# A change to a kernel

A Trainium2 kernel in Tile. Each change is traced through the code before it is run; then its result is given, and at the end why.

## The inputs

From the reference program:

~~~python
D_MODEL = 2048
BATCH = 1
SEQ = 128
DEPTH = 1
DEC_BATCH = 1
DEC_SEQ = 512
PAST_LEN = 256
GRID_W = 64
N_HEADS_A = 8
HEAD_K = 128
HEAD_V = 128
WIDTH_A = N_HEADS_A * HEAD_V
N_GROUPS_B = 8
GROUP_C = 128
WIDTH_B = N_GROUPS_B * GROUP_C
MIX_WIDTH = WIDTH_A + WIDTH_B
SGU_CHUNK = 128
DELTA_CHUNK = 64
SHORT_CONV = 5
FFN_CONV = 3
D_FF = 5632
N_MOD = 6
EPS = 1e-6
QK_WIDTH = N_HEADS_A * HEAD_K
QKV_WIDTH = 2 * QK_WIDTH + WIDTH_A
IN_OFFSETS = (QKV_WIDTH, QKV_WIDTH + WIDTH_A, QKV_WIDTH + WIDTH_A + 2 * N_HEADS_A,
              QKV_WIDTH + WIDTH_A + 4 * N_HEADS_A, QKV_WIDTH + WIDTH_A + 4 * N_HEADS_A + WIDTH_B)
P_IN = QKV_WIDTH + WIDTH_A + 4 * N_HEADS_A + 2 * WIDTH_B
kernel_name = "hybrid_gdn_gmlp_flow_step"
_first_inputs = setup_inputs
_narrow_inputs = setup_inputs
~~~

The reference program's inputs, by name, type and shape:

~~~text
x_prompt: float32 [1, 128, 2048]
x_sample: float32 [1, 512, 2048]
state_fwd: float32 [1, 1, 8, 128, 128]
state_bwd: float32 [1, 1, 8, 128, 128]
c: float32 [1, 2048]
c_ctx: float32 [2048]
w_ada: float32 [1, 2048, 12288]
b_ada: float32 [1, 12288]
norm1_w: float32 [1, 2048]
w_in: float32 [1, 2048, 6176]
conv_a_w: float32 [1, 1, 5, 3072]
a_log: float32 [1, 2, 8]
dt_bias: float32 [1, 2, 8]
gdn_norm_w: float32 [1, 128]
sgu_norm_w: float32 [1, 1024]
sgu_w: float32 [1, 8, 128, 128]
sgu_b: float32 [1, 8, 128]
w_out: float32 [1, 2048, 2048]
norm2_w: float32 [1, 2048]
w_up: float32 [1, 2048, 11264]
ffn_conv_w: float32 [1, 3, 3, 11264]
ffn_conv_b: float32 [1, 11264]
w_down: float32 [1, 5632, 2048]
final_norm_w: float32 [2048]
~~~

## The kernel

This version passes the check below. Parts that the changes do not touch are left out, as marked.

~~~python
from contextlib import ExitStack
import concourse.bass as bass
import concourse.tile as tile
from concourse import mybir
from concourse._compat import with_exitstack
F32 = mybir.dt.float32
F32R = mybir.dt.float32r
AF = mybir.ActivationFunctionType
ALU = mybir.AluOpType
PSUM = bass.MemoryType.PSUM
DRAM = bass.MemoryType.DRAM
D = 2048
KD = 16
TL, TC = 512, 128
T = TL + TC
HALF = 320
H = 8
NF = 44
EPS = 1e-6
CTX_OFF = 516
CONV_LEN = 644
ROWS, GW = 8, 64
NPAR = 5
SVAT = (1, 3, 5)
LOG = False
PACK = (("ident", 128), ("b_ada", 6 * KD), ("n1w", KD), ("n2w", KD), ("fnw", KD), ("dmask", 256), ("a_log", 16),
        ("dt_bias", 16), ("i16", 16), ("rmask", 2), ("lv", 32), ("nl32", 32), ("i32", 32), ("conv_a", 120),
        ("gdn_w", 1), ("sgu_nw", 8))
class Light:
    def __init__(self, gen, deps=(), lat=0.0):
        self.gen, self.deps, self.lat = gen, deps, lat
        self.ready, self.done = None, None
class Weave:
    def __init__(self):
        self.t = 0.0
        self.lights = []
        self.busy, self.used = {}, {}
    def charge(self, e, cost):
        self.busy[e] = max(self.busy.get(e, 0.0), self.t) + cost
        self.used[e] = cost
    def add(self, gen, deps=(), lat=0.0):
        x = Light(gen, deps, lat)
        self.lights.append(x)
        return x
    def _ready(self, x):
        if x.ready is None:
            if any(d.done is None for d in x.deps):
                return None
            x.ready = max([self.t if not x.deps else 0.0] + [d.done for d in x.deps]) + x.lat
        return x.ready
    def _advance(self, x):
        try:
            self.used = {}
            pe, lat = next(x.gen)
            self.t += pe
            x.ready = self.t
            for e, cost in self.used.items():
                if pe:
                    self.busy[e] = max(self.busy[e], self.t + 0.2 + cost)
                x.ready = max(x.ready, self.busy[e])
            x.ready += lat
        except StopIteration:
            x.done = self.t
            self.lights.remove(x)
    def poll(self):
        again = True
        while again:
            again = False
            for x in self.lights:
                r = self._ready(x)
                if r is not None and r <= self.t:
                    self._advance(x)
                    again = True
                    break
    def heavy(self, cost):
        self.t += cost
        self.poll()
    def finish(self, *xs):
        t0 = self.t
        while any(x.done is None for x in xs):
            rs = [(self._ready(x), n) for n, x in enumerate(self.lights)]
            r, n = min((r, n) for r, n in rs if r is not None)
            self.t = max(self.t, r)
            self._advance(self.lights[n])
        if LOG and self.t > t0 + 0.5:
            print(f"forced: {t0:.1f} -> {self.t:.1f}")
class Engine:
    def __init__(self, eng, wv, fixed, rate):
        self.eng, self.wv, self.fixed, self.rate = eng, wv, fixed, rate
    def __getattr__(self, name):
        f = getattr(self.eng, name)
        def call(**kw):
            n = 1
            for a in (kw["in_"] if name == "tensor_reduce" else kw["out"]).shape[1:]:
                n *= a
            self.wv.charge(self, self.fixed + n / self.rate)
            return f(**kw)
        return call
class Mark:
    def __init__(self, done=None):
        self.done = done
@with_exitstack
def hybrid_step_kernel(ctx: ExitStack, tc: tile.TileContext, i, o):
    nc = tc.nc
    wv = Weave()
    V, S = Engine(nc.vector, wv, 0.07, 960.0), Engine(nc.scalar, wv, 0.17, 1400.0)
    G, PE, SY = nc.gpsimd, nc.tensor, nc.sync
    ctx.enter_context(tc.manual_schedule())
    const = ctx.enter_context(tc.tile_pool(name="const", bufs=1))
    actp = ctx.enter_context(tc.tile_pool(name="act", bufs=16))
    wp = ctx.enter_context(tc.tile_pool(name="w", bufs=3))
    dram = ctx.enter_context(tc.tile_pool(name="dram", bufs=1, space=DRAM))
    psA = ctx.enter_context(tc.tile_pool(name="psA", bufs=2, space=PSUM))
    ps1 = ExitStack()
    psG = ps1.enter_context(tc.tile_pool(name="psG", bufs=3, space=PSUM))
    psB = ps1.enter_context(tc.tile_pool(name="psB", bufs=1, space=PSUM))
    def gbank():
        return psG.tile([128, 512], F32, tag="g", name="g")
    def cload(name, shape):
        t = const.tile(shape, F32, name=name)
        SY.dma_start(out=t, in_=i[name])
        return t
    reqs = []
    def want(src, n):
        reqs.append((src, n))
    KP = 512
    for e in range(8):
        want(i["w_sv0"][e], KP)
        if e >= 3:
            want(i["w_h"][e - 3, 0], KP)
    for j in range(NPAR):
        want(i["w_h"][j, 1], KP)
    for m in range(NPAR, 32):
        for hf in range(2):
            want(i["w_h"][m, hf], KP)
        if m % 4 == 3 and m // 4 in SVAT:
            u = SVAT.index(m // 4)
            for pc in range(8):
                for ci in ((u,) if u < 2 else (0, 1)):
                    want(i["w_sv12"][ci, pc], 272)
    for nm, n in (("w_u", 8), ("w_out", KD)):
        for m in range(n):
            for hf in range(2):
                want(i[nm][m, hf], KP)
    for g in range(NF // 4):
        for n in range(4):
            for m in (2 * (4 * g + n), 2 * (4 * g + n) + 1):
                for hf in range(2):
                    want(i["w_up"][m, hf], KP)
            if n == 0 and g:
                for dp in range(8):
                    want(i["w_down"][g - 1, dp], KP)
    for dp in range(8):
        want(i["w_down"][NF // 4 - 1, dp], KP)
    raws, pieces = {}, {}
    nxt = {"raw": 0, "conv": 0, "use": 0}
    def load_to(r):
        while nxt["raw"] <= min(r, len(reqs) - 1):
            src, n = reqs[nxt["raw"]]
            raw = wp.tile([128, 1024], F32, tag="wraw", name="wraw")
            SY.dma_start(out=raw[:, :2 * n], in_=src)
            raws[nxt["raw"]] = raw
            nxt["raw"] += 1
    def conv_to(p):
        while nxt["conv"] <= min(p, 2 * len(reqs) - 1):
# ... lines 166 to 169 left out
            hi = wp.tile([128, KP], F32R, tag="whi", name="whi", bufs=4)
            lo = wp.tile([128, KP], F32R, tag="wlo", name="wlo", bufs=4)
# ... lines 172 to 176 left out
            nxt["conv"] += 1
    def piece():
        p = nxt["use"]
        nxt["use"] += 1
        conv_to(p + 2)
        load_to(p // 2 + 2)
        return pieces.pop(p)
    def new_act(k):
        return (actp.tile([128, T + 2], F32R, tag="ahi", name=f"ahi{k}"),
                actp.tile([128, T + 2], F32R, tag="alo", name=f"alo{k}"))
    def split(src, k):
        hi, lo = new_act(k)
        S.activation(out=hi[:, :T], in_=src, func=AF.Copy)
        V.tensor_tensor(out=lo[:, :T], in0=src, in1=hi[:, :T].bitcast(F32), op=ALU.subtract)
        return hi, lo
    def mm3(outs, wh, wl, xs, first, last, ext=0):
        for n, (a, b) in enumerate(((wl, xs[0]), (wh, xs[1]), (wh, xs[0]))):
            for hh in range(2):
                c = slice(hh * HALF, (hh + 1) * HALF + hh * ext)
                PE.matmul(out=outs[hh], lhsT=a, rhs=b[:, c], start=first and n == 0, stop=last and n == 2)
    def kprod(outs, acts, k0, k1, first, last, ext=0):
        for k in range(k0, k1):
            if k % 4 == 0:
                hi, lo = piece()
            c = slice(k % 4 * 128, (k % 4 + 1) * 128)
            mm3(outs, hi[:, c], lo[:, c], acts[k], first and k == k0, last and k == k1 - 1, ext)
            yield 0.82
    def pa_tile():
        pt = psA.tile([128, 2, 512], F32, tag="pA", name="pA")
        return pt, [pt[:, 0, :HALF], pt[:, 1, :HALF]]
    def proj(acts, k0=0, k1=KD, after=None):
        pt, outs = pa_tile()
        for k, c in enumerate(kprod(outs, acts, k0, k1, True, True), k0):
            wv.heavy(c)
            if after is not None:
                after(k)
        return pt
    c_pad = cload("c_pad", [128, KD, 32])
    S.activation(out=c_pad, in_=c_pad, func=AF.Silu)
    mods = const.tile([128, 6, KD, 2], F32, name="mods")
    scm = const.tile([128, 2, KD, 2], F32, name="scm")
    CH = [[(0, 2 * e), (0, 2 * e + 1), (1, 2 * e), (1, 2 * e + 1)] for e in range(8)]
# ... lines 219 to 224 left out
    def ada_load_to(p, pool, last):
        while acur["n"] <= min(p, last):
            n = acur["n"]
            w = pool.tile([128, 2, 512], F32, tag="wada", name="wada")
            SY.dma_start(out=w, in_=i["w_ada"][n // 8, n % 8].rearrange("p (a b) -> p a b", a=2))
            aw[n] = w
            acur["n"] += 1
    def ada_piece(pa, ch, pc):
        w = aw.pop(ch * 8 + pc)
        for a in range(2):
            k = pc * 2 + a
            r = 32 * (k % 4)
            PE.matmul(out=pa[r:r + 32, :], lhsT=c_pad[:, k, :], rhs=w[:, a, :],
                      start=k < 4, stop=k >= 12, skip_group_check=True)
    def ada_finish(pa, ch, pool):
        asb = pool.tile([128, 512], F32, tag="asb", name="asb")
        S.activation(out=asb, in_=pa, func=AF.Copy)
        def rest():
            pm = pa
            for q in range(4):
                PE.transpose(out=pm[:, q * 128:(q + 1) * 128], in_=asb[:, q * 128:(q + 1) * 128],
                             identity=cs["ident"])
            am = pool.tile([128, 4, 2], F32, tag="am", name="am")
            V.tensor_reduce(out=am, in_=pm.rearrange("p (q g r) -> p q r g", q=4, g=4)[:, :, 0:2, :],
                            axis=mybir.AxisListType.X, op=ALU.add)
            runs = [(0, 4)] if CH[ch][0][0] == CH[ch][3][0] else [(0, 2), (2, 4)]
            for a, b in runs:
                m, k0 = CH[ch][a]
                ks = slice(k0, k0 + b - a)
                sh = [128, b - a, 2]
                V.tensor_tensor(out=mods[:, m, ks, :],
                                in0=am[:, a:b, :],
                                in1=cs["b_ada"][:, m, ks].unsqueeze(2).to_broadcast(sh), op=ALU.add)
                if m in (1, 4):
                    nw = cs["n1w" if m == 1 else "n2w"]
                    V.scalar_tensor_tensor(out=scm[:, m // 4, ks, :], in0=mods[:, m, ks, :], scalar=1.0,
                                           in1=nw[:, ks].unsqueeze(2).to_broadcast(sh),
                                           op0=ALU.add, op1=ALU.mult)
        return rest
    def ada_light(ch0, ch1, pool, spool, gap):
        for ch in range(ch0, ch1):
            pa = psB.tile([128, 512], F32, tag="pa", name="pa")
            for pc in range(8):
                ada_load_to(ch * 8 + pc + 1, pool, ch1 * 8 - 1)
                ada_piece(pa, ch, pc)
                yield 0.43, gap
            rest = ada_finish(pa, ch, spool)
            yield 0.0, 1.5
            rest()
            yield 0.43, gap
    def bcast_row(cols, get):
        a, b = get(), get()
        for c in range(5):
            PE.matmul(out=a[:, c * 128:(c + 1) * 128] if c < 4 else b[:, :128],
                      lhsT=cols[:, c:c + 1].to_broadcast([128, 128]), rhs=cs["ident"],
                      start=True, stop=True)
        return a, b
    def col_sums(acc, get):
        ps = get()
        for c in range(5):
            PE.matmul(out=ps[:, c:c + 1], lhsT=acc[:, c * 128:(c + 1) * 128], rhs=cs["ones"][:, 0:1],
                      start=True, stop=True)
        return ps
    def rsqrt5(ps, scale, eps, pool):
        r = pool.tile([128, 5], F32, tag="rs", name="rs")
        V.tensor_scalar(out=r, in0=ps[:, 0:5], scalar1=scale, scalar2=eps, op0=ALU.mult, op1=ALU.add)
        r2 = pool.tile([128, 5], F32, tag="rs2", name="rs2")
        G.tensor_tensor(out=r2, in0=r, in1=cs["mhalf"][:, 0:5], op=ALU.pow)
        return r2
    def sumsq(acc, src, first, pool, tag="sq"):
        if first:
            S.activation(out=acc, in_=src, func=AF.Square)
        else:
            sq = pool.tile([128, T], F32, tag=tag, name="sq")
            S.activation(out=sq, in_=src, func=AF.Square)
            V.tensor_tensor(out=acc, in0=acc, in1=sq, op=ALU.add)
    svss = const.tile([128, 5, 3], F32, name="svss")
    rsv = const.tile([128, 5], F32, name="rsv")
    def sv_outs(n, get):
        a0, _ = pa_tile()
        a1, _ = pa_tile()
        g = get()
        return [a0[:, 0, :n], a0[:, 1, :n], a1[:, 0, :n], a1[:, 1, :n], g[:, :n]]
    def sv_k(outs, k, acts, wts, n):
        hi, lo = wts
        for t in range(5):
            tk = slice(t * 128, (t + 1) * 128)
            xh, xl = acts[k][0][:, tk], acts[k][1][:, tk]
            PE.matmul(out=outs[t], lhsT=xh, rhs=lo, start=k == 0, stop=False)
            PE.matmul(out=outs[t], lhsT=xh, rhs=hi, start=False, stop=False)
            PE.matmul(out=outs[t], lhsT=xl, rhs=hi, start=False, stop=k == KD - 1)
            yield 3 * n / 2400.0
    def sv_finish(outs, ci, col0, n, skip, get):
        for t in range(5):
            g = get()[:, :n]
            S.activation(out=g, in_=outs[t][:, skip:skip + n], func=AF.Gelu_apprx_tanh)
            G.dma_start(out=svd[:, t, col0:col0 + n], in_=g)
            S.activation(out=outs[t][:, skip:skip + n], in_=g, func=AF.Square, accum_out=svss[:, t, ci:ci + 1])
    mixd = dram.tile([KD, 128, T], F32, name="mixd")
    svd = dram.tile([128, 5, 1024], F32, name="svd")
    gcd = dram.tile([80, 128], F32, name="gcd")
    pard = dram.tile([NPAR, 128, 2, HALF], F32, name="pard")
    abr = const.tile([128, 5, 32], F32, name="abr")
    hs = []
    with tc.tile_pool(name="start", bufs=1) as sp, tc.tile_pool(name="start2", bufs=2) as sp2, \
            tc.tile_pool(name="start7", bufs=6) as sp7:
        xs, xq = [], []
        for q in range(4):
            t = sp.tile([128, 4, T], F32, name=f"xq{q}")
            SY.dma_start(out=t, in_=i["xT"][:, q * 4:(q + 1) * 4, :])
            xq.append(t)
        pk = const.tile([128, sum(n for _, n in PACK)], F32, name="pk")
# ... lines 337 to 345 left out
        for nm, v, n in (("ones", 1.0, 128), ("half", 0.5, 8), ("mhalf", -0.5, 8)):
            cs[nm] = const.tile([128, n], F32, name=nm)
            nc.vector.memset(cs[nm], v)
        acc = sp.tile([128, T], F32, name="acc")
# ... lines 350 to 353 left out
        pa0 = psB.tile([128, 512], F32, tag="pa", name="pa")
        for pc in range(2):
# ... lines 356 to 359 left out
        bcs = sp.tile([128, T], F32, name="bcs")
        V.tensor_copy(out=bcs[:, :TL], in_=bc[0])
        V.tensor_copy(out=bcs[:, TL:], in_=bc[1][:, :TC])
        for k in range(2):
            V.tensor_tensor(out=xs[k], in0=xs[k], in1=bcs, op=ALU.mult)
        def modulate_k(k):
            x = xs[k]
            if k > 1:
                V.tensor_tensor(out=x, in0=x, in1=bcs, op=ALU.mult)
            for seg, r in ((slice(0, TL), 0), (slice(TL, T), 1)):
                V.tensor_scalar(out=x[:, seg], in0=x[:, seg], scalar1=scm[:, 0, k, r:r + 1],
                                scalar2=mods[:, 0, k, r:r + 1], op0=ALU.mult, op1=ALU.add)
            hs.append(split(x, k))
        pend = []
        outs = None
        def half_tile(j):
            pt, po = pa_half()
            for _ in kprod(po, hs, 0, 8, True, True):
                yield
            par = wp.tile([128, 1024], F32, tag="wraw", name="par")[:, 0:T].rearrange("p (a b) -> p a b", a=2)
            for hh in range(2):
                S.activation(out=par[:, hh, :], in_=pt[hh][:, :HALF], func=AF.Copy)
            G.dma_start(out=pard[j], in_=par)
        def pa_half():
            pt = [gbank(), gbank()]
            return pt, [p[:, :HALF] for p in pt]
        gq = []
        def g0():
            gq.append(0)
            return xq[3].rearrange("p a b -> p (a b)")[:, 480 * len(gq) - 480:480 * len(gq)]
        def sv_stage(e):
            for a in range(2):
                wts = piece()
                for _ in sv_k(outs, 2 * e + a, hs, wts, KP):
                    yield
            if e == 7:
                for t in range(5):
                    V.tensor_copy(out=abr[:, t, :], in_=outs[t][:, 0:32])
                sv_finish(outs, 0, 0, 480, 32, g0)
            if e >= 3:
                yield from half_tile(e - 3)
        def work(n):
            for _ in range(n):
                while pend:
                    if next(pend[0], 1) is None:
                        break
                    pend.pop(0)
        for e in range(8):
            pa = psB.tile([128, 512], F32, tag="pa", name="pa") if e else pa0
            for pc in range(8):
                if e or pc > 1:
                    ada_load_to(e * 8 + pc + 4, sp7, 63)
                    ada_piece(pa, e, pc)
                if pc == 3 and e:
                    if outs is None:
                        outs = sv_outs(KP, gbank)
                    pend.append(sv_stage(e - 1))
                work(3)
            rest = ada_finish(pa, e, sp2)
            work(2)
            rest()
            modulate_k(2 * e)
            modulate_k(2 * e + 1)
        pend.append(sv_stage(7))
        for p in pend:
            for _ in p:
                pass
    gate = {}
    for nm in ("gc", "neg", "es", "egl", "beta"):
        gate[nm] = const.tile([128, 5, 2, H], F32, name=nm)
    dmask = cs["dmask"]
    def gates(gp):
        tri = hp.tile([128, 10, 128], F32, tag="DT", name="tri")[:, 0:4, :]
        G.dma_start(out=tri, in_=i["tri"])
        alog, dtb = cs["a_log"], cs["dt_bias"]
        yield 0.0, 0.0
        a = gp.tile([128, 5, 16], F32, name="a")
        V.tensor_tensor(out=a, in0=abr[:, :, 0:16], in1=dtb.unsqueeze(1).to_broadcast([128, 5, 16]),
                        op=ALU.add)
        e = gp.tile([128, 5, 16], F32, name="e")
        S.activation(out=e, in_=a, func=AF.Abs)
        S.activation(out=e, in_=e, func=AF.Exp, scale=-1.0)
        z = gp.tile([128, 5, 16], F32, name="z")
        V.tensor_scalar(out=z, in0=e, scalar1=2.0, scalar2=None, op0=ALU.add)
        V.reciprocal(out=z, in_=z)
        V.tensor_tensor(out=z, in0=z, in1=e, op=ALU.mult)
        z2 = gp.tile([128, 5, 16], F32, name="z2")
        V.tensor_tensor(out=z2, in0=z, in1=z, op=ALU.mult)
        p = gp.tile([128, 5, 16], F32, name="p")
        V.tensor_scalar(out=p, in0=z2, scalar1=1.0 / 17, scalar2=None, op0=ALU.mult)
        for n in (15, 13, 11, 9, 7, 5, 3):
            V.scalar_tensor_tensor(out=p, in0=p, scalar=1.0 / n, in1=z2, op0=ALU.add, op1=ALU.mult)
        V.scalar_tensor_tensor(out=p, in0=p, scalar=1.0, in1=z, op0=ALU.add, op1=ALU.mult)
        V.tensor_scalar(out=a, in0=a, scalar1=0.0, scalar2=None, op0=ALU.max)
        V.scalar_tensor_tensor(out=a, in0=p, scalar=2.0, in1=a, op0=ALU.mult, op1=ALU.add)
        S.activation(out=alog, in_=alog, func=AF.Exp)
        gl = gp.tile([128, 5, 2, H], F32, name="gl")
        V.scalar_tensor_tensor(out=gl.rearrange("p c d h -> p c (d h)"), in0=a, scalar=-1.0,
                               in1=alog.unsqueeze(1).to_broadcast([128, 5, 16]),
                               op0=ALU.mult, op1=ALU.mult)
        b = gate["beta"].rearrange("p c d h -> p c (d h)")
        S.activation(out=b, in_=abr[:, :, 16:32], func=AF.Exp, scale=-1.0)
        V.tensor_scalar(out=b, in0=b, scalar1=1.0, scalar2=None, op0=ALU.add)
        V.reciprocal(out=b, in_=b)
        yield 0.0, 9.0
        ps = gbank()
        pv = [ps[:, j * 80:(j + 1) * 80].rearrange("p (c d h) -> p c d h", c=5, d=2) for j in range(3)]
        for d in range(2):
            PE.matmul(out=pv[0][:, :, d, :], lhsT=tri[:, d, :], rhs=gl[:, :, d, :], start=True, stop=True)
            PE.matmul(out=pv[1][:, :, d, :], lhsT=tri[:, 2 + d, :], rhs=gl[:, :, d, :], start=True, stop=True)
        PE.matmul(out=pv[2], lhsT=cs["ones"], rhs=gl, start=True, stop=True)
        V.tensor_copy(out=gate["gc"], in_=pv[0])
        ghc = gp.tile([128, H, 5, 2], F32, name="ghc")
        for d in range(2):
            V.tensor_copy(out=ghc[:, :, :, d], in_=gate["gc"][:, :, d, :].rearrange("p c h -> p h c"))
        S.activation(out=gate["neg"], in_=pv[0], func=AF.Exp)
        V.tensor_scalar(out=gate["neg"], in0=gate["neg"], scalar1=-1.0, scalar2=None, op0=ALU.mult)
        S.activation(out=gate["es"], in_=pv[1], func=AF.Exp)
        S.activation(out=gate["egl"], in_=pv[2], func=AF.Exp)
        yield 1.1, 2.5
        pt = gbank()
        PE.transpose(out=pt[:80, :128], in_=ghc.rearrange("p h c d -> p (h c d)"), identity=cs["ident"])
        gr = hp.tile([128, 128], F32, tag="sqk", name="gr")[:80, :]
        V.tensor_copy(out=gr, in_=pt[:80, :128])
        G.dma_start(out=gcd, in_=gr)
        yield 0.1, 0.0
    hd = ExitStack()
    hp = hd.enter_context(tc.tile_pool(name="hd", bufs=1))
    hp2 = hd.enter_context(tc.tile_pool(name="hd2", bufs=2))
# ... lines 489 to 491 left out
    for n in range(2):
        pd = hp.tile([128, 648], F32, name=f"pad{n}")
        G.memset(pd, 0.0)
        pads.append(pd)
    UF = hp.tile([128, 10, 128], F32, name="UF")
    G.memset(UF, 0.0)
    T64 = hp.tile([128, 5, 64], F32, name="T64")
    G.memset(T64, 0.0)
    npad = [0]
    def off(c):
        return c * 128 if c < 4 else CTX_OFF
    def blk(b):
        return slice(32 * b, 32 * b + 32)
# ... lines 505 to 508 left out
    def load_part(j):
        t = wp.tile([128, 1024], F32, tag="wraw", name="part")[:, 0:T].rearrange("p (a b) -> p a b", a=2)
        SY.dma_start(out=t, in_=pard[j])
        return t
    def out_gate(pt, sg, j):
        src = pt[:, :, :HALF]
        if j < NPAR:
            part = load_part(j)
            yield 0.0, 3.0
            V.tensor_tensor(out=part, in0=src, in1=part, op=ALU.add)
            src = part
        S.activation(out=sg.rearrange("p (a b) -> p a b", a=2), in_=src, func=AF.Silu)
        yield 0.0, 0.0
    def conv(pt, idx, dst, j):
        part = None
        if j < NPAR:
# ... lines 525 to 534 left out
        V.tensor_scalar(out=dst, in0=pd[:, 0:CONV_LEN], scalar1=cw[:, idx, 0:1], scalar2=None, op0=ALU.mult)
# ... lines 536 to 539 left out
        S.activation(out=dst, in_=dst, func=AF.Silu)
    dload, tailed = {}, [Mark() for _ in range(H)]
    def delta_load(h):
        S0 = hp.tile([128, 2, 128], F32, tag="S0", name="S0", bufs=2)
        G.dma_start(out=S0, in_=i["states"][:, h].rearrange("d p e -> p d e"))
        R = hp.tile([128, 10, 128], F32, tag="LT", name="Rr")
        G.dma_start(out=R, in_=gcd[10 * h:10 * h + 10, :].rearrange("u t -> (u t)").unsqueeze(0)
                    .to_broadcast([128, 1280]).rearrange("p (u t) -> p u t", u=10))
        dload[h] = (S0, R)
    def delta(h, KQ, Vt, sg, vfree, tails):
# ... lines 550 to 552 left out
        Kt = hp.tile([128, 5, 128], F32, tag="Kt", name="Kt")
        Vn = hp.tile([128, 5, 128], F32, tag="Vn", name="Vn")
        pk, pc = gbank(), gbank()
# ... lines 556 to 562 left out
        V.tensor_copy(out=Kt[:, 0:4, :], in_=pk.rearrange("p (c t) -> p c t", c=4))
        V.tensor_copy(out=Kt[:, 4, :], in_=pc[:, 0:128])
        vfree.done = wv.t
        ssk = hp.tile([128, 5], F32, tag="ssk", name="ssk")
        sqk = hp.tile([128, 128], F32, tag="sqk", name="sqk")
        for c in range(5):
            S.activation(out=sqk, in_=Kt[:, c, :], func=AF.Square, accum_out=ssk[:, c:c + 1])
        DT = hp.tile([128, 10, 128], F32, tag="DT", name="DT")
# ... lines 571 to 575 left out
        S.activation(out=DT, in_=DT, func=AF.Exp)
        V.tensor_scalar(out=ssk, in0=ssk, scalar1=EPS, scalar2=None, op0=ALU.add)
        nk = hp.tile([128, 5], F32, tag="nk", name="nk")
        G.tensor_tensor(out=nk, in0=ssk, in1=cs["half"][:, 0:5], op=ALU.pow)
        rk = hp.tile([128, 5], F32, tag="rk", name="rk")
        V.reciprocal(out=rk, in_=ssk)
        rb = hp.tile([128, 5, 2], F32, tag="rb", name="rb")
        V.tensor_tensor(out=rb, in0=beh, in1=rk.unsqueeze(2).to_broadcast([128, 5, 2]), op=ALU.mult)
        rbs = hp.tile([128, 5, 2], F32, tag="rbs", name="rbs")
        V.tensor_tensor(out=rbs, in0=rb, in1=esh, op=ALU.mult)
        for c in range(5):
            S.activation(out=Vn[:, c, :], in_=ovs[c], func=AF.Copy, scale=nk[:, c:c + 1])
        R = hp.tile([128, 8, 128], F32, tag="R", name="R")
        S.activation(out=R, in_=Rr[:, 0:8, :], func=AF.Exp)
        yield 1.1, -1.0
        LT = hp.tile([128, 10, 128], F32, tag="LT", name="LT")
# ... lines 592 to 607 left out
        Ls = hp.tile([128, 10, 32], F32, tag="s1", name="Ls")
# ... lines 609 to 611 left out
        V.tensor_tensor(out=Ls, in0=Ls, in1=i32.unsqueeze(1).to_broadcast([128, 10, 32]), op=ALU.add)
        Ll = hp.tile([128, 10, 32], F32, tag="s3", name="Ll")
        V.transpose(out=Ll[:, 0::2, :], in_=Ls[:, 0::2, :])
        S.activation(out=Ll[:, 1::2, :], in_=Ls[:, 1::2, :], func=AF.Copy)
        Lr = hp.tile([128, 10, 32], F32, tag="s2", name="Lr")
        V.transpose(out=Lr, in_=Ll)
        Lc = hp.tile([128, 10, 16], F32, tag="Lc", name="Lc")
        V.tensor_scalar(out=Lc, in0=Ll[:, :, 0:16], scalar1=rmask[:, 0:1], scalar2=None, op0=ALU.mult)
        V.scalar_tensor_tensor(out=Lc, in0=Ll[:, :, 16:32], scalar=rmask[:, 1:2], in1=Lc,
                               op0=ALU.mult, op1=ALU.add)
        W16 = hp.tile([128, 10, 16], F32, tag="W16", name="W16")
        tm = hp.tile([128, 10, 16], F32, tag="tm", name="tm")
        V.tensor_copy(out=W16, in_=i16.unsqueeze(1).to_broadcast([128, 10, 16]))
        def row(r):
            t = hp.tile([128, 10, 16], F32, tag="Lrow", name="Lrow", bufs=2)
            if r < 16:
                V.stream_shuffle(out=t[:, :, :r + 1], in_=Lc[:, :, :r + 1], mask=[r] * 16 + [16 + r] * 16)
            return t
# ... lines 630 to 637 left out
        scan = hp.tile([128, 20, 128], F32, tag="scan", name="scan")
        W = hp.tile([128, 10, 32], F32, tag="W", name="W")
        V.tensor_scalar(out=W[:, :, 0:16], in0=W16, scalar1=rmask[:, 0:1], scalar2=None, op0=ALU.mult)
        V.tensor_scalar(out=W[:, :, 16:32], in0=W16, scalar1=rmask[:, 1:2], scalar2=None, op0=ALU.mult)
        X = hp.tile([128, 10, 32], F32, tag="X", name="X")
        V.transpose(out=X, in_=W)
        yield 0.0, 0.3
        def quads(a, b):
            ps = gbank()
            p3 = ps[:, 0:320].rearrange("p (u t) -> p u t", u=10)
            for u in range(10):
                for q in range(4):
                    PE.matmul(out=p3[blk(q), u, :], lhsT=a[blk(q), u, :], rhs=b[blk(q), u, :],
                              start=True, stop=True)
            return p3
        p3 = quads(Lr, X)
        P = hp.tile([128, 10, 32], F32, tag="s1", name="P")
        V.tensor_tensor(out=P, in0=p3, in1=lv.unsqueeze(1).to_broadcast([128, 10, 32]), op=ALU.mult)
# ... lines 656 to 659 left out
        S.activation(out=KQ[:, 1, :], in_=KQ[:, 1, :], func=AF.Square)
        p3 = quads(W, P)
        Tt = hp.tile([128, 10, 32], F32, tag="s2", name="Tt")
        Uu = hp.tile([128, 10, 32], F32, tag="s3", name="Uu")
        V.tensor_tensor(out=Tt[:, 0::2, :], in0=X[:, 0::2, :], in1=p3[:, 0::2, :], op=ALU.add)
        V.tensor_tensor(out=Uu[:, 1::2, :], in0=X[:, 1::2, :], in1=p3[:, 1::2, :], op=ALU.add)
        V.transpose(out=Tt[:, 1::2, :], in_=Uu[:, 1::2, :])
        V.transpose(out=Uu[:, 0::2, :], in_=Tt[:, 0::2, :])
# ... lines 668 to 675 left out
        Q = hp.tile([128, 5, 32], F32, tag="Q", name="Q")
        V.tensor_copy(out=Q, in_=p3)
# ... lines 678 to 708 left out
        Q6 = hp.tile([128, 5, 64], F32, tag="Q6", name="Q6")
        V.tensor_copy(out=Q6, in_=p3)
# ... lines 711 to 717 left out
        S.mul(out=UF[halves[0], 0::2, halves[1]], in_=p3[halves[0]], mul=-1.0)
        V.tensor_scalar(out=UF[halves[1], 1::2, halves[0]], in0=p3[halves[1]], scalar1=-1.0,
                        scalar2=None, op0=ALU.mult)
# ... lines 721 to 723 left out
        nst = hp.tile([128, 2, 128], F32, tag="nst", name="nst")
        sts = {0: S0[:, 0, :], 7: S0[:, 1, :]}
        for s in range(5):
            cd = [(s, 0), (3 - s, 1)] if s < 4 else [(4, 0), (4, 1)]
            pss, rr, vds = [], [], []
            for c, d in cd:
                ps = gbank()
                pss.append(ps)
                if s < 4:
                    PE.matmul(out=ps[:, 0:128], lhsT=KQ[:, 0, off(c):off(c) + 128], rhs=sts[2 * c + d],
                              start=True, stop=True)
                    r = hp.tile([128, 128], F32, tag=f"r{d}", name="r")
# ... lines 736 to 742 left out
            for n, (c, d) in enumerate(cd):
                PE.matmul(out=pss[n][:, 128:256], lhsT=UF[:, 2 * c + d, :], rhs=rr[n], start=True, stop=True)
                if s != 3:
                    vd = hp.tile([128, 128], F32, tag=f"vd{d}", name="vd")
# ... lines 747 to 764 left out
        G.dma_start(out=o["states"][:, h].rearrange("d p e -> p d e"), in_=nst)
        po, pc = gbank(), gbank()
        for c in range(5):
            oo = po[:, c * 128:(c + 1) * 128] if c < 4 else pc[:, 0:128]
            mms = [(scan[:, 8 + 2 * c + d, :], DT[:, 2 * c + d, :]) for d in range(2)]
            if c < 4:
                mms += [(sts[2 * c + d], R[:, 2 * c + d, :]) for d in range(2)]
            for n, (a, b) in enumerate(mms):
                PE.matmul(out=oo, lhsT=a, rhs=b, start=n == 0, stop=n == len(mms) - 1)
        tails.append(wv.add(delta_tail(h, KQ, sg, scan, po, pc)))
        yield 3.9, 0.0
    def delta_tail(h, KQ, sg, scan, po, pc):
        y = scan[:, 0:5, :].rearrange("p a b -> p (a b)")
        for seg, pp in ((slice(0, TL), po), (slice(TL, T), pc[:, 0:TC])):
            S.activation(out=y[:, seg], in_=pp, func=AF.Square)
            V.scalar_tensor_tensor(out=sg[:, seg], in0=pp, scalar=gw, in1=sg[:, seg],
                                   op0=ALU.mult, op1=ALU.mult)
# ... lines 782 to 789 left out
        V.tensor_tensor(out=sg[:, :TL], in0=sg[:, :TL], in1=b0, op=ALU.mult)
        V.tensor_tensor(out=sg[:, TL:], in0=sg[:, TL:], in1=b1[:, :TC], op=ALU.mult)
        G.dma_start(out=mixd[h], in_=sg)
        tailed[h].done = wv.t
        yield 1.1, 0.0
    def sv_unit(u):
        if u < 2:
            a0, a1 = pa_tile()[0], pa_tile()[0]
            outs = [a0[:, 0, :272], a0[:, 1, :272], a1[:, 0, :272], a1[:, 1, :272]]
            jobs = [(k, (u,), range(4)) for k in range(KD)]
        else:
            a0 = pa_tile()[0]
            outs = [a0[:, 0, :272], a0[:, 1, :272]]
            jobs = [(2 * pc + a, (ci,), (4,)) for pc in range(8) for ci in range(2) for a in range(2)]
        for k, (ci,), ts in jobs:
            hi, lo = piece()
            for t in ts:
                out = outs[t] if u < 2 else outs[ci]
                xh, xl = (x[:, t * 128:(t + 1) * 128] for x in hs[k])
                PE.matmul(out=out, lhsT=xh, rhs=lo, start=k == 0, stop=False)
                PE.matmul(out=out, lhsT=xh, rhs=hi, start=False, stop=False)
                PE.matmul(out=out, lhsT=xl, rhs=hi, start=False, stop=k == KD - 1)
                wv.heavy(0.345)
        gs = []
        for n in range(0, len(outs), 2):
            g = wp.tile([128, 1024], F32, tag="wraw", name="svg")[:, 0:544].rearrange("p (a b) -> p a b", a=2)
            for a in range(2):
                S.activation(out=g[:, a, :], in_=outs[n + a], func=AF.Gelu_apprx_tanh)
            dst = svd[:, n:n + 2, 480 + 272 * u:752 + 272 * u] if u < 2 else \
                svd[:, 4, 480:1024].rearrange("p (a b) -> p a b", a=2)
            G.dma_start(out=dst, in_=g)
            gs += [g[:, 0, :], g[:, 1, :]]
        junk = gbank()[:, :272]
        for n, g in enumerate(gs):
            t, ci = (n, 1 + u) if u < 2 else (4, 1 + n)
            S.activation(out=junk, in_=g, func=AF.Square, accum_out=svss[:, t, ci:ci + 1])
    def sv_norm():
        yield 0.0, 3.0
        rs = hp.tile([128, 5], F32, name="rs_sv")
        V.tensor_reduce(out=rs, in_=svss, axis=mybir.AxisListType.X, op=ALU.add)
        V.tensor_scalar(out=rs, in0=rs, scalar1=1.0 / 1024, scalar2=EPS, op0=ALU.mult, op1=ALU.add)
        G.tensor_tensor(out=rsv, in0=rs, in1=cs["mhalf"][:, 0:5], op=ALU.pow)
        yield 0.0, 1.5
    wv.busy.clear()
    gpool = hd.enter_context(tc.tile_pool(name="gates", bufs=1))
    lg = wv.add(gates(gpool), [Mark(0.0)], 4.0)
    wv.poll()
    deltas, vfree, tails = [], [], []
    for h in range(H):
# ... lines 839 to 841 left out
        KQ = hp2.tile([128, 2, CONV_LEN], F32, tag="KQ", name="KQ")
        Vt = hp.tile([128, CONV_LEN], F32, tag="V", name="V")
        sg = hp2.tile([128, T], F32, tag="sg", name="sg")
        cl = []
        for j, dst in enumerate((KQ[:, 1, :], KQ[:, 0, :], Vt, None)):
            pt = proj(hs, 0 if 4 * h + j >= NPAR else 8)
            if h == 0 and j == 0:
                la = wv.add(ada_light(8, 20, hp2, hp, 5.6))
            if j < 3:
                cl.append(wv.add(conv(pt, 3 * h + j, dst, 4 * h + j), cl[-1:] + (vfree[-1:] if j == 2 else [])))
                wv.poll()
            else:
                cl.append(wv.add(out_gate(pt, sg, 4 * h + j)))
                wv.poll()
        deps = cl + [lg] + deltas[-1:]
        vfree.append(Mark())
        if h == 0:
            wv.finish(lg)
            delta_load(0)
        deltas.append(wv.add(delta(h, KQ, Vt, sg, vfree[-1], tails), deps, 0.3))
        if LOG:
            print(f"head {h} projected at {wv.t:.1f}", [d.done and round(d.done) for d in deltas])
        if h in SVAT:
            sv_unit(SVAT.index(h))
        if h == SVAT[2]:
            ln = wv.add(sv_norm())
    def sgu(g, pt):
        ug = hp.tile([128, CONV_LEN], F32, tag="V", name="ug")[:, 0:T]
        S.activation(out=ug.rearrange("p (a b) -> p a b", a=2), in_=pt[:, :, :HALF], func=AF.Gelu_apprx_tanh)
        sv = wp.tile([128, 1024], F32, tag="wraw", name="sv")[:, 0:T].rearrange("p (t c) -> p t c", t=5)
        SY.dma_start(out=sv, in_=svd[:, :, g * 128:(g + 1) * 128])
        wb = hp2.tile([128, 2, 128], F32, tag="sgwb", name="sgwb")
        SY.dma_start(out=wb, in_=i["sgu_wb"][:, g])
        yield 0.0, 4.0
        V.tensor_tensor(out=sv, in0=sv, in1=rsv.unsqueeze(2).to_broadcast([128, 5, 128]), op=ALU.mult)
        yield 0.0, 1.0
        pa, pb = gbank(), gbank()
        for t in range(5):
            PE.matmul(out=pa[:, t * 128:(t + 1) * 128] if t < 4 else pb[:, 0:128],
                      lhsT=sv[:, t, :], rhs=wb[:, 0, :], start=True, stop=True)
        mf = early[g % 2] if g < EARLY else holds[8 + g]
        mt = mf.rearrange("p (t i) -> p t i", t=5)
        V.scalar_tensor_tensor(out=mt[:, 0:4, :], in0=pa.rearrange("p (t i) -> p t i", t=4),
                               scalar=snw[:, g:g + 1],
                               in1=wb[:, 1, :].unsqueeze(1).to_broadcast([128, 4, 128]),
                               op0=ALU.mult, op1=ALU.add)
        V.scalar_tensor_tensor(out=mt[:, 4, :], in0=pb[:, 0:128], scalar=snw[:, g:g + 1],
                               in1=wb[:, 1, :], op0=ALU.mult, op1=ALU.add)
        V.tensor_tensor(out=mf, in0=mf, in1=ug, op=ALU.mult)
        if g < EARLY:
            G.dma_start(out=mixd[8 + g], in_=mf)
        yield 1.1, 0.0
    EARLY = 5
    early, holds, ms, sgs = [], [], [], []
    def early_alloc():
        t = hp2.tile([128, 2, CONV_LEN], F32, tag="KQ", name="mixe")
        early.extend(t[:, a, 0:T] for a in range(2))
        yield 0.0, 0.0
    def mix_load():
        for t in (hp.tile([128, 20, 128], F32, tag="scan", name="mixh"), hp.tile([128, 10, 128], F32, tag="LT", name="mixh"),
                  hp.tile([128, 10, 128], F32, tag="DT", name="mixh"), UF):
            t = t.rearrange("p a b -> p (a b)").rearrange("p (a b) -> p a b", b=T)
            holds.extend(t[:, a, :] for a in range(t.shape[1]))
        t = hp2.tile([128, 2, CONV_LEN], F32, tag="KQ", name="mixh")
        holds.extend(t[:, a, 0:T] for a in range(2))
        holds.append(hp.tile([128, 5, 128], F32, tag="Kt", name="mixh").rearrange("p a b -> p (a b)"))
        holds.extend(early)
        holds.append(hp.tile([128, 5, 128], F32, tag="Vn", name="mixh").rearrange("p a b -> p (a b)"))
# ... lines 910 to 912 left out
    def mix_load2():
        for k in range(8, 8 + EARLY):
            (SY if k < 7 + EARLY else G).dma_start(out=holds[k], in_=mixd[k])
        yield 0.0, 0.0
    def mix_split(k):
        if k < 14:
            ms.append(split(holds[k], k))
# ... lines 920 to 932 left out
    def mix_last(k):
        if k == 14:
            wv.finish(sgs[7])
            ms.append(split(holds[15], 15))
    pt0 = proj(ms, after=mix_last)
    hd.close()
    x1p = ctx.enter_context(tc.tile_pool(name="x1", bufs=1))
    fp = ctx.enter_context(tc.tile_pool(name="ff", bufs=1))
    fp2 = ctx.enter_context(tc.tile_pool(name="ff2", bufs=2))
    x1, h2 = [], []
    fcw = fp.tile([128, 2 * NF, 9], F32, name="fcw")
    SY.dma_start(out=fcw, in_=i["ffn_w"])
    fcb = fp.tile([128, 2 * NF], F32, name="fcb")
    SY.dma_start(out=fcb, in_=i["ffn_b"])
    NP = (ROWS + 2) * (GW + 2)
    fpads = []
    for n in range(2):
        pd = fp.tile([128, NP + TC + 2], F32, name=f"fpad{n}")
        G.memset(pd, 0.0)
        fpads.append(pd)
    def residual(pt, k, m):
        x = x1[k]
        for seg, hh, b, r in ((slice(0, HALF), 0, slice(0, HALF), 0),
                              (slice(HALF, TL), 1, slice(0, TL - HALF), 0),
                              (slice(TL, T), 1, slice(TL - HALF, HALF), 1)):
            V.scalar_tensor_tensor(out=x[:, seg], in0=pt[:, hh, b], scalar=mods[:, m, k, r:r + 1],
                                   in1=x[:, seg], op0=ALU.mult, op1=ALU.add)
    def h2_split(k):
        hi, lo = new_act(k)
        for seg, r in ((slice(0, TL), 0), (slice(TL, T), 1)):
            sc = scm[:, 1, k, r:r + 1]
            S.activation(out=hi[:, seg], in_=x1[k][:, seg], func=AF.Copy, scale=sc)
            V.scalar_tensor_tensor(out=lo[:, seg], in0=x1[k][:, seg], scalar=sc,
                                   in1=hi[:, seg].bitcast(F32), op0=ALU.mult, op1=ALU.subtract)
        V.tensor_copy(out=hi[:, T:], in_=mods[:, 3, k, :])
        V.tensor_tensor(out=lo[:, T:], in0=mods[:, 3, k, :], in1=hi[:, T:].bitcast(F32), op=ALU.subtract)
        h2.append((hi, lo))
    with tc.tile_pool(name="ada2", bufs=2) as ap2, tc.tile_pool(name="ada1", bufs=1) as ap1:
        la = wv.add(ada_light(20, 24, ap2, ap1, 4.4))
        acc = fp.tile([128, T], F32, tag="bcs", name="acc")
        for k in range(KD):
            x = x1p.tile([128, T], F32, name=f"x1_{k}")
# ... lines 975 to 988 left out
    def norm2():
        yield 0.0, 10.0
        r2 = rsqrt5(col_sums(acc, gbank), 1.0 / D, EPS, fp)
        yield 0.6, 2.6
        bc = bcast_row(r2, gbank)
        bcs = fp.tile([128, T], F32, tag="bcs", name="bcs")
        S.activation(out=bcs[:, :TL], in_=bc[0], func=AF.Copy)
        S.activation(out=bcs[:, TL:], in_=bc[1][:, :TC], func=AF.Copy)
        bcss.append(bcs)
        yield 1.1, 0.0
    ln2 = wv.add(norm2())
    with tc.tile_pool(name="gg", bufs=5) as ggp:
        def up(m, tag):
            pt, _ = pa_tile()
            for c in kprod([pt[:, 0, :HALF], pt[:, 1, :HALF + 2]], h2, 0, KD, True, True, 2):
                wv.heavy(c)
            acc = fp2.tile([128, T], F32, tag=tag, name=tag)
            return acc, wv.add(upconv(m, pt, acc), [ln2])
        def upconv(m, pt, acc):
# ... lines 1008 to 1011 left out
            wsh = fp2.tile([128, 2], F32, tag="wsh", name="wsh")
# ... lines 1013 to 1042 left out
        def gate_mul(gt, vl, hi, lo):
            S.activation(out=gt, in_=gt, func=AF.Silu)
            yield 0.0, 0.8
            V.tensor_tensor(out=vl, in0=gt, in1=vl, op=ALU.mult)
            S.activation(out=hi, in_=vl, func=AF.Copy)
            yield 0.0, 0.8
            V.tensor_tensor(out=lo, in0=vl, in1=hi.bitcast(F32), op=ALU.subtract)
        def gated(n):
            gt, l1 = up(2 * n, "gt")
            vl, l2 = up(2 * n + 1, "vl")
            hi = ggp.tile([128, T], F32R, tag="ghi", name="ghi")
            lo = ggp.tile([128, T], F32R, tag="glo", name="glo")
            return (hi, lo), wv.add(gate_mul(gt, vl, hi, lo), [l1, l2], 0.0)
        def down(g, gs, ls):
            def part(d, q0, q1):
                (hi, lo), pt = ws[d], pts[d]
                for q in range(q0, q1):
                    c = slice(q * 128, (q + 1) * 128)
                    mm3([pt[:, 0, :HALF], pt[:, 1, :HALF]], hi[:, c], lo[:, c], gs[q], q == 0, q == 3)
                    wv.heavy(0.82)
# ... lines 1063 to 1065 left out
            for d in range(KD):
                if d not in ws:
                    for e in range(d, max(d + 1, early)):
                        ws[e] = piece()
                        pts[e] = psD.tile([128, 2, 512], F32, tag="d", name="d")
# ... lines 1071 to 1079 left out
        for g in range(NF // 4):
            cur = []
            for n in range(4):
                cur.append(gated(4 * g + n))
                if g == 0 and n == 0:
                    wv.finish(ln2)
                    ps1.close()
                    psD = ctx.enter_context(tc.tile_pool(name="psD", bufs=2, space=PSUM))
# ... lines 1088 to 1091 left out
        facc = fp.tile([128, T], F32, tag="bcs", name="facc")
# ... lines 1093 to 1098 left out
        bcs = fp.tile([128, T], F32, tag="bcs", name="rf")
        S.activation(out=bcs[:, :TL], in_=bc[0], func=AF.Copy)
        V.tensor_copy(out=bcs[:, TL:], in_=bc[1][:, :TC])
# ... lines 1102 to 1104 left out
OUTS = {"y": (128, KD, T), "states": (2, H, 128, 128)}
def layout(**x):
# ... lines 1107 to 1109 left out
    A = {}
# ... lines 1111 to 1127 left out
    def tiles(w):
        n = w.shape[1] // 128
        return w.reshape(2, 8, 128, n, 128).transpose(3, 0, 2, 1, 4).reshape(n, 2, 128, 1024)
    A["w_h"] = tiles(w[:, :4096]).reshape(4, 8, 2, 128, 1024).transpose(1, 0, 2, 3, 4).reshape(32, 2, 128, 1024)
    A["w_u"] = tiles(w[:, 4128:5152])
    def rows(w):
        return w.reshape(8, 2, 128, w.shape[1]).transpose(0, 2, 1, 3).reshape(8, 128, -1)
# ... lines 1135 to 1168 left out
def kernel(**inputs):
# ... lines 1170 to 1174 left out
    ins = {k: nc.dram_tensor(f"in_{k}", v.shape, F32, kind="ExternalInput").ap() for k, v in arrays.items()}
    outs = {k: nc.dram_tensor(f"out_{k}", s, F32, kind="ExternalOutput").ap() for k, s in OUTS.items()}
# ... lines 1177 to 1183 left out
~~~

## The check

Each version is built for the chip and then run in the instruction-level simulator with its race detector on. The run must end, and the outputs must be finite and agree with the reference within bounds. A version can fail by a data race, a semaphore race, a deadlock, NaN or inf, wrong values, a read of memory that it has not written, or a refusal by the build. The simulator fills memory that was never written with NaN and refuses most reads of bytes that still belong to an earlier tile. Tile gives a tile its slot at its first write; tiles of one tag take their slots in the order in which the code first writes them, while other ready work may be reordered; a deadlock over slots is found when the kernel is built. The race detector takes semaphore waits and drains, with what follows from them, as order. Queue order serves between TensorE's matmuls and transposes, except in the row-tile case below; on another engine it does not order a compute instruction's write after an earlier compute instruction's read, whatever the distance. It also counts as data races, when nothing orders them, two engines on one PSUM bank and 32-partition quadrant, reads included; two matmuls from different row tiles of one tiling mode into one bank and quadrant; and two Pool instructions in which different Q7 cores both read or both write the same 16 partitions, the cores being counted from each operand's start partition. A wait on an engine's compute instruction covers its earlier compute instructions. Most reads of SBUF or PSUM bytes last written under another tensor's name are refused, padding included.

## Change 1, to the kernel above

~~~diff
--- before.py
+++ after.py
@@ -21,7 +21,7 @@
 CONV_LEN = 644
 ROWS, GW = 8, 64
 NPAR = 5
-SVAT = (1, 3, 5)
+SVAT = (2, 5)
 LOG = False
 PACK = (("ident", 128), ("b_ada", 6 * KD), ("n1w", KD), ("n2w", KD), ("fnw", KD), ("dmask", 256), ("a_log", 16),
         ("dt_bias", 16), ("i16", 16), ("rmask", 2), ("lv", 32), ("nl32", 32), ("i32", 32), ("conv_a", 120),
@@ -136,8 +136,7 @@
         if m % 4 == 3 and m // 4 in SVAT:
             u = SVAT.index(m // 4)
             for pc in range(8):
-                for ci in ((u,) if u < 2 else (0, 1)):
-                    want(i["w_sv12"][ci, pc], 272)
+                want(i["w_sv12"][u, pc], 272)
     for nm, n in (("w_u", 8), ("w_out", KD)):
         for m in range(n):
             for hf in range(2):
@@ -261,8 +260,12 @@
                                            in1=nw[:, ks].unsqueeze(2).to_broadcast(sh),
                                            op0=ALU.add, op1=ALU.mult)
         return rest
+    hold = [False, False]
     def ada_light(ch0, ch1, pool, spool, gap):
         for ch in range(ch0, ch1):
+            while hold[0]:
+                yield 0.0, 1.0
+            hold[1] = True
             pa = psB.tile([128, 512], F32, tag="pa", name="pa")
             for pc in range(8):
                 ada_load_to(ch * 8 + pc + 1, pool, ch1 * 8 - 1)
@@ -271,6 +274,7 @@
             rest = ada_finish(pa, ch, spool)
             yield 0.0, 1.5
             rest()
+            hold[1] = False
             yield 0.43, gap
     def bcast_row(cols, get):
         a, b = get(), get()
@@ -793,36 +797,26 @@
         tailed[h].done = wv.t
         yield 1.1, 0.0
     def sv_unit(u):
-        if u < 2:
-            a0, a1 = pa_tile()[0], pa_tile()[0]
-            outs = [a0[:, 0, :272], a0[:, 1, :272], a1[:, 0, :272], a1[:, 1, :272]]
-            jobs = [(k, (u,), range(4)) for k in range(KD)]
-        else:
-            a0 = pa_tile()[0]
-            outs = [a0[:, 0, :272], a0[:, 1, :272]]
-            jobs = [(2 * pc + a, (ci,), (4,)) for pc in range(8) for ci in range(2) for a in range(2)]
-        for k, (ci,), ts in jobs:
-            hi, lo = piece()
-            for t in ts:
-                out = outs[t] if u < 2 else outs[ci]
-                xh, xl = (x[:, t * 128:(t + 1) * 128] for x in hs[k])
-                PE.matmul(out=out, lhsT=xh, rhs=lo, start=k == 0, stop=False)
-                PE.matmul(out=out, lhsT=xh, rhs=hi, start=False, stop=False)
-                PE.matmul(out=out, lhsT=xl, rhs=hi, start=False, stop=k == KD - 1)
-                wv.heavy(0.345)
+        hold[0] = True
+        while hold[1]:
+            wv._advance(la)
+        outs = [t[:, a, :272] for t in (pa_tile()[0], pa_tile()[0]) for a in range(2)]
+        outs.append(psB.tile([128, 512], F32, tag="pa", name="pa")[:, :272])
+        for k in range(KD):
+            for c in sv_k(outs, k, hs, piece(), 272):
+                wv.heavy(c)
         gs = []
-        for n in range(0, len(outs), 2):
+        for n in (0, 2, 4):
             g = wp.tile([128, 1024], F32, tag="wraw", name="svg")[:, 0:544].rearrange("p (a b) -> p a b", a=2)
-            for a in range(2):
+            m = min(2, 5 - n)
+            for a in range(m):
                 S.activation(out=g[:, a, :], in_=outs[n + a], func=AF.Gelu_apprx_tanh)
-            dst = svd[:, n:n + 2, 480 + 272 * u:752 + 272 * u] if u < 2 else \
-                svd[:, 4, 480:1024].rearrange("p (a b) -> p a b", a=2)
-            G.dma_start(out=dst, in_=g)
-            gs += [g[:, 0, :], g[:, 1, :]]
+                gs.append(g[:, a, :])
+            G.dma_start(out=svd[:, n:n + m, 480 + 272 * u:752 + 272 * u], in_=g[:, 0:m, :])
+        hold[0] = False
         junk = gbank()[:, :272]
-        for n, g in enumerate(gs):
-            t, ci = (n, 1 + u) if u < 2 else (4, 1 + n)
-            S.activation(out=junk, in_=g, func=AF.Square, accum_out=svss[:, t, ci:ci + 1])
+        for t, g in enumerate(gs):
+            S.activation(out=junk, in_=g, func=AF.Square, accum_out=svss[:, t, 1 + u:2 + u])
     def sv_norm():
         yield 0.0, 3.0
         rs = hp.tile([128, 5], F32, name="rs_sv")
@@ -863,7 +857,7 @@
             print(f"head {h} projected at {wv.t:.1f}", [d.done and round(d.done) for d in deltas])
         if h in SVAT:
             sv_unit(SVAT.index(h))
-        if h == SVAT[2]:
+        if h == SVAT[1]:
             ln = wv.add(sv_norm())
     def sgu(g, pt):
         ug = hp.tile([128, CONV_LEN], F32, tag="V", name="ug")[:, 0:T]
~~~

### Trace

1. Hunks, in order.
 - `SVAT = (2, 5)`: two sv units, after heads 2 and 5.
 - Request list: 8 requests of width 272 per unit, `i["w_sv12"][u, pc]`.
 - `hold = [False, False]`: a Python handshake around each `ada_light` chunk, which owns the one `psB` slot (tag `pa`, 1 bank).
 - `sv_unit`: five outputs (two `psA` tiles plus one `psB` tile), the loop goes through `sv_k`, three `svg` tiles of tag `wraw` (pool `wp`, bufs=3), then Squares into `svss[:, t, 1 + u:2 + u]`.
 - `sv_norm` starts after `SVAT[1]`.

2. Request count against use. Is the piece stream still in step? One request of `2 * n` columns gives two pieces, as `2 * len(reqs)` in `conv_to` says. A unit asks 8 requests, so 16 pieces, and `for k in range(KD)` calls `piece()` 16 times. The position is after m = 11 and m = 23, and `sv_unit` runs after j = 3 of heads 2 and 5, that is after m = 11 and m = 23. The streams agree.

3. `svss` and `svd`. `sv_finish` writes column 0 for all five t. The unit writes columns 1 and 2 for t = 0..4, so the reduce over 3 columns finds all 15 written. `svd` columns are 480:752 and 752:1024 for n:n+m, with m = 2, 2, 1, so rows 0..4 are covered. The last DMA takes `g[:, 0:1, :]`, which is written; the unwritten half of that tile is not read.

4. The handshake. Can `while hold[1]: wv._advance(la)` spin forever? A chunk sets `hold[1] = True` before its tile and False after `rest()`, and each `_advance` moves the generator one yield, so at most about ten trips end it. A light that meets `hold[0]` yields `0.0, 1.0`; its ready time becomes t + 1, so `poll` does not loop on it. If `la` has ended, `hold[1]` is already False. For ch 20..23, `hold[0]` is False.

5. The `psB` bank. The earlier `pa` tile has its last reader, the `tensor_reduce` in `rest()`, issued before `hold[1] = False`. The unit's own `pa` tile is last read by the Gelu at n = 4, issued before `hold[0] = False`. Each user therefore finishes in code order before the next one's first write, and Tile places the semaphore. The unit opens with `start=k == 0` on 128 output partitions; the next chunk opens each quadrant with `start=k < 4`. The Trainium skill's PSUM page states that the first matmul clears the bits over the bank and the quadrants written, so neither user inherits sums.

6. `psA`. The two new tiles take the slots of j = 2 and j = 3. For j = 3, `out_gate` has no deps and j >= NPAR, so the `poll` after its add issues the Silu that reads it. For j = 2 the conv's reads must have been issued before the unit's matmul that takes that slot. Part of `conv` is left out, as are lines 839 to 841, so the pace of deltas with the slack moved to heads 2 and 5 cannot be settled here.

7. The `wraw` slots. Which tiles of this tag are alive when the three `svg` tiles are written? Let the last piece of a unit be p = 2r + 1 (the unit starts on an even piece and takes 16). `piece()` does `conv_to(p + 2)`, up to piece 2r + 3, which belongs to raw r + 1. It then does `load_to(p // 2 + 2)`, up to raw r + 2. So raw r + 2 has been written by its DMA, and its conversion is issued only by the next `piece()`, in the next head's projection. Lines 166 to 169 are left out, but the piece-to-raw ratio is fixed by the count in step 2.

8. Run of the tail loop with 3 slots. Raw r + 2 holds one.
 - n = 0: `svg` 0 is first written by its Gelu, second slot (raw r is spent).
 - n = 2: `svg` 1, third slot (raw r + 1 is spent).
 - n = 4: `svg` 2 needs a slot. Candidates are raw r + 2, whose reader comes after this unit, and `svg` 0 and 1.

 Could `svg` 0 be free? `gs.append(g[:, a, :])` keeps it for `S.activation(out=junk, in_=g, func=AF.Square, ...)`, and that loop stands after all the Gelu writes of the three tiles. Its release therefore depends on Squares that come later in the code and on the same Scalar queue.

9. Does any other order release a slot? `ctx.enter_context(tc.manual_schedule())` keeps code order, and there is no `wv.heavy` or `poll` between the n = 0 and n = 4 trips, so no light and no `conv_to` runs between them. Taking slots in rotation instead gives raw r + 2's slot to `svg` 2, and that reader is later still. Either way the Gelu at n = 4 waits on an instruction behind it.

10. The same count for the code before: u < 2 made two `svg` tiles, plus raw r + 2, giving exactly 3; u = 2 made one. The third tile is the overflow: 4 live tiles in 3 slots. In unit 1 (head 5) requests follow as well (m = 24 on), so the count is the same; unit 0 at head 2 meets it first.

11. Weighing. The handshake, the `psB` sharing, the piece counts and the `svss` cover all close. The delta pace in step 6 is only possible. The `wraw` cycle is certain on every schedule and is found over slots when the kernel is built. The forecast is a deadlock at the first `sv_unit`, on the Gelu into the third `svg` tile.

Verdict before the run: it deadlocks (chance of passing: 5 in 100).

### Result

The version deadlocked.

~~~text
DeadlockException: Deadlock detected!
Tile svg_4451 (needed by I-4452, InstActivation from kernel.py::97) is waiting for a slot of tag 'wraw' of pool 'w' (bufs=3); all of that tag's slots are held by svg_4443, svg_4447, wraw_4330.
Tile pa_4476 (needed by I-4479, InstMatmult from kernel.py::236) is waiting for a slot of tag 'pa' (without tag= or offset=, a tile's tag is its name) of pool 'psB' (bufs=1); all of that tag's slots are held by pa_3761.
If the tiles on a line above must be live at the same time, raise bufs= for their tag or give some of them another tag.
  line 1171, in kernel: with tile.TileContext(nc) as tc:
~~~

## Trying a fix

Steps 7 to 9 found it: the Gelu I-4452 needs svg_4451 while svg_4443 and svg_4447 await later Squares and wraw_4330 awaits the next projection. pa_4476 only waits behind it, for pa_3761, which I-4452 reads. Each Square must precede the third tile.

~~~diff
--- before.py
+++ after.py
@@ -806,5 +806,4 @@
             for c in sv_k(outs, k, hs, piece(), 272):
                 wv.heavy(c)
-        gs = []
         for n in (0, 2, 4):
             g = wp.tile([128, 1024], F32, tag="wraw", name="svg")[:, 0:544].rearrange("p (a b) -> p a b", a=2)
@@ -812,10 +811,8 @@
             for a in range(m):
                 S.activation(out=g[:, a, :], in_=outs[n + a], func=AF.Gelu_apprx_tanh)
-                gs.append(g[:, a, :])
+                S.activation(out=outs[n + a], in_=g[:, a, :], func=AF.Square,
+                             accum_out=svss[:, n + a, 1 + u:2 + u])
             G.dma_start(out=svd[:, n:n + m, 480 + 272 * u:752 + 272 * u], in_=g[:, 0:m, :])
         hold[0] = False
-        junk = gbank()[:, :272]
-        for t, g in enumerate(gs):
-            S.activation(out=junk, in_=g, func=AF.Square, accum_out=svss[:, t, 1 + u:2 + u])
     def sv_norm():
         yield 0.0, 3.0
~~~

All readers of the first svg tile, its two Squares and its DMA, now precede the third tile's Gelu, so two svg slots plus the prefetched raw suffice. Each Square overwrites the bank its Gelu has read, as sv_finish does, and needs no psG slot. The psB tile stays in use until its Square, still before hold[0] is cleared. The pace of the deltas at heads 2 and 5 rests partly on left-out lines and remains the main risk. Chance of passing: 87 in 100.

The patched version passed the check.

The run confirms that the cycle over `wraw` is gone and that the pace left open in step 6 holds; the patched version was not run on a chip. "Each Square must precede the third tile" is too strong: it is enough that the two Squares of the first `svg` tile do. The patch cures the fault and keeps the change, giving up the `junk` bank and holding each output bank until its Square.

## Why change 1 failed

The deciding rule is in the message: a tile waits while all slots of its tag are held. The code supplies the count. Before the change a unit took at most two `svg` tiles, which with the one prefetched raw filled `bufs=3` exactly, so Squares placed after the loop did no harm.

On a chip. The build stops while the instructions are being ordered, so no program exists and nothing reaches a chip.

The trace in hindsight. Steps 7 to 10 decided it and reached the real cause; the message lists exactly the three holders they count. The numbers of those steps hold when recounted.

Step 9's "keeps code order" and step 11's "certain on every schedule" rest on the meaning of `manual_schedule()`, which the printed code does not show. Were the Squares free to move ahead of the third Gelu, the first `svg` tile could be released. The first result supports the reading, and the patched version, which moves those Squares ahead in the code, passed.

Step 6 rested partly on left-out lines; the pass shows that the pace suffices in the patched version. That unit 0 is the one that stops is likely; the message does not name it.

To carry over. When the order is fixed and a loop takes more tiles of a tag shared with a prefetch stream, count the tiles prefetched but not yet consumed, every tile whose last reader stands after the loop and any other tile still in use inside it, and compare the sum with `bufs`.
